# A change to a kernel

A Trainium2 kernel in Tile. Each change is traced through the code before it is run; then its result is given, and at the end why.

## The inputs

From the reference program:

~~~python
D_MODEL = 1024
BATCH = 1
SEQ = 2048
DEPTH = 2
DEC_BATCH = 1
DEC_SEQ = 32
PAST_LEN = 1024
CHUNK = 64
PLE_DIM = 256
D_BRANCH = D_MODEL // 2
CONV_A = 3
CONV_B = 31
C_HEADS = 4
C_CHUNK = 128
D_HEADS = 8
D_HEAD_DIM = D_BRANCH // D_HEADS
Q_BLOCK = 128
N_AB_LAYERS = (DEPTH + 1) // 2
N_CD_LAYERS = DEPTH // 2
AB_IN = 7 * D_BRANCH
CD_IN = 7 * D_BRANCH
EPS = 1e-6
kernel_name = 'hybrid_conv_sgmlp_stickbreak_stream_step'
_first_inputs = setup_inputs
_narrow_inputs = setup_inputs
~~~

The reference program's inputs, by name, type and shape:

~~~text
x_prompt: float32 [1, 2048, 1024]
x_sample: float32 [1, 32, 1024]
state_a_conv: float32 [1, 1, 2, 512]
state_b_conv: float32 [1, 1, 30, 512]
cache_d_k: float32 [1, 1, 1024, 8, 64]
cache_d_v: float32 [1, 1, 1024, 8, 64]
p_prompt: float32 [2, 1, 2048, 256]
p_sample: float32 [2, 1, 32, 256]
norm_g: float32 [2, 1024]
ple_gate: float32 [2, 1024, 1024]
ple_proj: float32 [2, 256, 1024]
ab_w_in: float32 [1, 1024, 3584]
a_conv_w: float32 [1, 3, 512]
b_conv_w: float32 [1, 31, 512]
b_ln_g: float32 [1, 512]
b_ln_b: float32 [1, 512]
ab_w_out: float32 [1, 1024, 1024]
cd_w_in: float32 [1, 1024, 3584]
c_ln_g: float32 [1, 512]
c_ln_b: float32 [1, 512]
c_ws: float32 [1, 4, 128, 128]
c_b: float32 [1, 4, 128]
cd_w_out: float32 [1, 1024, 1024]
final_g: float32 [1024]
~~~

## The kernel

This version passes the check below. Parts that the changes do not touch are left out, as marked.

~~~python
from collections import deque
from contextlib import ExitStack
import concourse.bass as bass
import concourse.tile as tile
from concourse import mybir
from concourse.masks import make_identity
F32 = mybir.dt.float32
F32R = mybir.dt.float32r
BF16 = mybir.dt.bfloat16
AF = mybir.ActivationFunctionType
ALU = mybir.AluOpType
PSUM = bass.MemoryType.PSUM
DRAM = bass.MemoryType.DRAM
P = 128
EPS = 1e-6
T = 2080
CW = (352, 352, 352, 352, 352, 320)
LC = (0, 352, 704, 0, 352, 704)
HC = ((0, 1, 2), (3, 4, 5))
HW_ = (1056, 1024)
HOFF = (0, 1056)
CMAX = 352
# ... lines 23 to 35 left out
K_NG, K_FG, K_CB, K_CA, K_BG, K_BB, K_CG, K_CBB = 0, 16, 24, 148, 160, 164, 168, 172
K_N = 176
# ... lines 38 to 56 left out
class Build:
    def __init__(self, tc, I, O):
        self.tc, self.nc, self.I, self.O = tc, tc.nc, I, O
        self.ready = set()
        self.lanes = []
        self.done_use = set()
        self.slots = {}
# ... lines 64 to 71 left out
    def need(self, *keys):
        n = 0
        for key in keys:
            while key not in self.ready:
                moved = bool(self.later)
                self.flush(True)
                moved |= self.pump()
                n += 1
                assert moved and n < 20000, f"nothing brings {key}"
    def drain(self, lane):
# ... lines 82 to 85 left out
    def lane(self, rate, *gens):
        l = Lane(rate)
        for g in gens:
            l.add(g)
        self.lanes.append(l)
        return l
# ... lines 92 to 102 left out
    def flush(self, all_=False):
        while self.later and (all_ or self.later[0][0] <= self.nstep):
            _, out, in_, key = self.later.popleft()
            self.nc.sync.dma_start(out, in_)
            if key is not None:
                self.ready.add(key)
    def split(self, hi, lo, src):
        self.nc.scalar.copy(hi, src)
        self.nc.vector.tensor_sub(lo, src, hi.bitcast(F32))
# ... lines 112 to 120 left out
    def tmp(self, tag, w, dt=F32, bufs=None):
        kw = {} if bufs is None else {"bufs": bufs}
        pool = self.tq if tag in ("sg", "zz") else self.tp
        t = pool.tile([P, CMAX], dt, tag=tag, name=tag, **kw)
        return t[:, :w]
    def plan(self, phases):
        steps, n = [], 0
        self.wsrc = []
        for ph, (half, srcs) in enumerate(phases):
# ... lines 130 to 139 left out
        for s, (ph, m, i, ci) in enumerate(steps):
            last[i] = s
            lastuse[(ph, ci)] = s
        self.steps = steps
        self.after = {}
# ... lines 145 to 149 left out
        self.wt, self.wf = {}, {}
# ... lines 151 to 154 left out
                t = self.wp.tile([P, 4, P], F32, tag="wf", name=f"wf{i}_{k}", bufs=2)
# ... lines 156 to 166 left out
    def run_phase(self, ph, epi, upto=99):
        nc = self.nc
        while self.steps and self.steps[0][0] == ph and self.steps[0][1] < upto:
            _, m, i, ci = self.steps.pop(0)
            self.need(("op", ph, ci))
            half = self.half_of[ph]
            c = HC[half][ci]
            w = CW[c]
            wt, x = self.wt[i], self.slots[(ph, ci)]
            self.pre(ph, m, c)
            ps = self.pm.tile([P, 512], F32, tag="mm", name="mm")[:, :w]
            n = 0
            for k in range(8):
                for a, b in ((0, 0), (0, 1), (1, 0)):
                    nc.tensor.matmul(ps, wt[:, a, k, :], x[:, b, k, :w], start=(n == 0), stop=(n == 23))
# ... lines 182 to 184 left out
            epi(m, c, w, ps)
            s = self.nstep
            self.nstep += 1
            for k in self.userel.get(s, ()):
                self.done_use.add(k)
                self.slots.pop(k)
            for i2 in self.after.get(s, ()):
                self.wconv(i2)
            self.flush()
            self.tick()
    def pre(self, ph, m, c):
        f = self.rowsrc.get(ph)
# ... lines 197 to 205 stand in the diff
        t = self.sp.tile([P, 2, 8, CMAX], F32R, tag="op", name=f"op{ph}_{ci}", bufs=3)
        self.slots[(ph, ci)] = t
        return t
    def prep_sbuf(self, ph, half, name):
        for ci in range(3):
            c = HC[half][ci]
            w = CW[c]
            while (ph - 1, ci) not in self.done_use:
                yield
            x = self.slot(ph, ci)
            for k in range(0, 8, 2):
                while (name, half, k, c) not in self.ready or (name, half, k + 1, c) not in self.ready:
                    yield
                src = self.R[:, k : k + 2, LC[c] : LC[c] + w]
                self.split(x[:, 0, k : k + 2, :w], x[:, 1, k : k + 2, :w], src)
                yield
            self.ready.add(("op", ph, ci))
    def prep_dram(self, ph, half, src, cond=None, norm=None):
        nc = self.nc
        pieces = [(ci, k) for ci in range(3) for k in range(0, 8, 2)]
        st = {}
# ... lines 227 to 269 stand in the diff
        self.rsqrt(out, ps, w)
    def start(self):
        nc, I = self.nc, self.I
        with ExitStack() as es:
            q = es.enter_context(self.tc.tile_pool(name="q0", bufs=1, reuse_waits="tile"))
            xl = {}
            def xload(c):
                t = q.tile([P, 8, CMAX], F32, tag="xs", name="xs", bufs=2)[:, :, : CW[c]]
                nc.sync.dma_start(t, I["x"][c][:, :, : CW[c]])
                xl[c] = t
            def stats():
                for c in range(6):
                    w = CW[c]
                    x = xl.pop(c)
# ... lines 284 to 290 stand in the diff
                        else:
                            nc.gpsimd.tensor_add(a, a, sq)
                        yield
                    nc.gpsimd.tensor_add(acc, a[:, 0], a[:, 1])
                    for _ in range(4):
                        yield
                    r = self.rp.tile([P, CMAX], F32, tag=f"r{c}", name=f"rstd0_{c}")[:, :w]
                    self.rstd[(0, c)] = r
                    self.rms(acc, r, w)
                    yield
                    if c < 3:
                        s = self.slot(0, c)
                        for k in range(0, 8, 2):
                            for d in range(2):
                                g = K_NG + k + d
                                nc.vector.scalar_tensor_tensor(
                                    out=x[:, k + d], in0=x[:, k + d], scalar=self.kc[:, g : g + 1], in1=r,
                                    op0=ALU.mult, op1=ALU.mult)
                            self.split(s[:, 0, k : k + 2, :w], s[:, 1, k : k + 2, :w], x[:, k : k + 2])
                            yield
                        self.ready.add(("op", 0, c))
                    if c + 2 < 6:
# ... lines 313 to 326 stand in the diff
                if n < len(seq):
                    l, c = seq[n]
                    f = q.tile([P, 2, CMAX], F32, tag="pf", name="pf", bufs=2)[:, :, : CW[c]]
                    nc.sync.dma_start(f, I["p"][l, c][:, :, : CW[c]])
                    pf[n] = f
            def pconv(n):
                if n < len(seq):
                    w = CW[seq[n][1]]
                    t = q.tile([P, 2, 2, CMAX], F32R, tag="pt", name="pt", bufs=2)
# ... lines 336 to 360 stand in the diff
                        self.tick()
                        if n == 8 and m == 0:
                            self.wload(0)
                        if n == 9 and m < 3:
                            self.wconv(m)
# ... lines 366 to 373 stand in the diff
        ph = 0 if half == 0 else 3
        q, R = self.l0p, self.R
        NP = 1024
        U, prod, sg = {}, {}, {}
        def segs(c, w, hist):
            lc = LC[c]
# ... lines 380 to 395 left out
        def pieces(hist):
# ... lines 397 to 399 left out
        def conv_b_dve(j):
            while ("u", j) not in self.ready:
                yield
            u = U[j]
            n = NP + 62 if half == 0 else NP
            acc = self.pacc.tile([P, 1536], F32, tag="acc", name="acc")
            wb = K_CB + 31 * j
            nc.vector.tensor_scalar(out=acc[:, :n], in0=u[:, 0:n], scalar1=self.kc[:, wb : wb + 1], scalar2=None, op0=ALU.mult)
            yield
            for t in range(1, 30):
                nc.vector.scalar_tensor_tensor(out=acc[:, :n], in0=u[:, t : t + n], scalar=self.kc[:, wb + t : wb + t + 1],
                                               in1=acc[:, :n], op0=ALU.mult, op1=ALU.add)
                yield
            for a, b, d in pieces(30):
                nc.vector.scalar_tensor_tensor(out=R[:, 4 + j, d : d + b - a], in0=u[:, 30 + a : 30 + b],
                                               scalar=self.kc[:, wb + 30 : wb + 31], in1=acc[:, a:b], op0=ALU.mult, op1=ALU.add)
            self.ready.add(("conv", j))
            yield
        def conv_b_pool(j):
            while ("u", j) not in self.ready:
                yield
            u = U[j]
            n = NP + 62 if half == 0 else NP
            wb = K_CB + 31 * j
            for a, b, d in pieces(30):
                nc.scalar.activation(R[:, 4 + j, d : d + b - a], u[:, a:b], AF.Copy, scale=self.kc[:, wb : wb + 1])
            yield
            for t in range(1, 31):
                f = q.tile([P, NP + 62], F32, tag="cv", name="cvt", bufs=2)
                nc.scalar.activation(f[:, :n], u[:, t : t + n], AF.Copy, scale=self.kc[:, wb + t : wb + t + 1])
                for a, b, d in pieces(30):
                    nc.gpsimd.tensor_add(R[:, 4 + j, d : d + b - a], R[:, 4 + j, d : d + b - a], f[:, a:b])
                yield
            self.ready.add(("conv", j))
            yield
        def conv_a(j):
# ... lines 436 to 438 left out
            f = q.tile([P, NP + 62], F32, tag="cv", name="cva", bufs=2)
            nc.vector.tensor_scalar(out=f[:, :n], in0=p[:, 0:n], scalar1=self.kc[:, wa : wa + 1], scalar2=None, op0=ALU.mult)
            nc.vector.scalar_tensor_tensor(out=f[:, :n], in0=p[:, 1 : 1 + n], scalar=self.kc[:, wa + 1 : wa + 2],
                                           in1=f[:, :n], op0=ALU.mult, op1=ALU.add)
# ... lines 443 to 452 stand in the diff
            for j in range(4):
                s = self.tmp("sg", w, bufs=self.nsg)
                nc.scalar.activation(s, v[:, j], AF.Sigmoid, bias=self.kc[:, K_BB + j : K_BB + j + 1], scale=self.kc[:, K_BG + j : K_BG + j + 1])
                nc.gpsimd.tensor_scalar(out=v[:, j], in0=v[:, j], scalar1=self.kc[:, K_BG + j : K_BG + j + 1],
                                        scalar2=self.kc[:, K_BB + j : K_BB + j + 1], op0=ALU.mult, op1=ALU.add)
                nc.gpsimd.tensor_mul(v[:, j], v[:, j], s)
                yield
            self.ready.add(("ln", half, c))
        def epi(m, c, w, ps):
            kind, j = AB_ORDER[m]
            col = LC[c]
            lastc = c == HC[half][2]
            if kind == "b_glu":
                s = self.tmp("sg", w, bufs=self.nsg)
                nc.scalar.activation(s, ps, AF.Sigmoid)
                sg[(j, c)] = s
            elif kind == "b_val":
                if j not in U:
                    U[j] = q.tile([P, NP + 92], F32, tag="u", name=f"u{j}", bufs=4)
                    init_row(U[j], j, 30, self.keep_b[:, j], I["sb"][:, j])
                s = sg.pop((j, c))
                for a, b, d in segs(c, w, 30):
                    nc.vector.tensor_mul(U[j][:, d : d + b - a], ps[:, a:b], s[:, a:b])
# ... lines 476 to 482 left out
            elif kind == "a_c":
                if j not in prod:
                    prod[j] = q.tile([P, NP + 36], F32, tag="prod", name=f"prod{j}", bufs=2)
                    init_row(prod[j], j, 2, self.keep_a[:, j], I["sa"][:, j])
                s = sg.pop((j, c))
                for a, b, d in segs(c, w, 2):
                    nc.vector.tensor_mul(prod[j][:, d : d + b - a], ps[:, a:b], s[:, a:b])
# ... lines 490 to 492 left out
            elif kind == "a_z":
                s = self.tmp("sg", w, bufs=self.nsg)
                nc.scalar.activation(s, ps, AF.Sigmoid)
                z = self.tmp("zz", w, bufs=2)
                nc.vector.tensor_mul(z, ps, s)
                nc.gpsimd.tensor_mul(R[:, j, col : col + w], R[:, j, col : col + w], z)
            elif kind == "a_b":
                nc.vector.tensor_mul(R[:, j, col : col + w], ps, R[:, j, col : col + w])
                self.ready.add(("cat", half, j, c))
            else:
                self.need(("ln", half, c))
                s = self.tmp("sg", w, bufs=self.nsg)
                nc.scalar.activation(s, ps, AF.Sigmoid)
                z = self.tmp("zz", w, bufs=2)
                nc.vector.tensor_mul(z, ps, s)
                nc.vector.tensor_mul(R[:, 4 + j, col : col + w], R[:, 4 + j, col : col + w], z)
                self.ready.add(("cat", half, 4 + j, c))
# ... lines 510 to 519 stand in the diff
        nc = self.nc
        def t(tag):
            return self.lp.tile([P, CMAX], F32, tag=tag, name=tag, bufs=2)[:, :w]
        a, b = t("l1"), t("l2")
# ... lines 524 to 529 stand in the diff
        nc.tensor.matmul(ps, self.on512, a, start=True, stop=True)
        for j in range(4):
            nc.vector.tensor_sub(v[:, j], v[:, j], ps)
        yield
        a = t("l1")
# ... lines 535 to 542 left out
        ps = self.stat_tile()[:, :w]
        nc.tensor.matmul(ps, self.on512, a, start=True, stop=True)
        r = t("l2")
        self.rsqrt(r, ps, w)
# ... lines 547 to 549 left out
    def out_proj(self, ph, half):
        nc, R = self.nc, self.R
        def epi(m, c, w, ps):
            col = LC[c]
            nc.vector.tensor_add(R[:, m, col : col + w], ps, self.rows.pop((ph, m, c)))
            self.ready.add(("h1", half, m, c))
        self.run_phase(ph, epi)
    def gate(self, ph, half, lay):
        nc, R = self.nc, self.R
        acc = {}
        def fin(c, w, a):
            for _ in range(2 if half == 1 and lay == 1 and c == 5 else 6):
                yield
            if lay == 0:
                r = self.rp.tile([P, CMAX], F32, tag=f"r{c}", name=f"rstd1_{c}")[:, :w]
                self.rstd[(1, c)] = r
                self.rms(a, r, w)
                self.ready.add(("rstd1", c))
                yield
                return
# ... lines 570 to 583 stand in the diff
            col = LC[c]
            row = R[:, m, col : col + w]
            s = self.tmp("sg", w, bufs=self.nsg)
            nc.scalar.activation(s, ps, AF.Sigmoid)
            nc.gpsimd.tensor_mul(s, s, self.rows.pop((ph, m, c)))
            nc.vector.tensor_add(row, row, s)
            if lay == 0:
                self.store(self.h2D[half][:, m, col : col + w], row, 1, ("h2", half, m, c))
            if c not in acc:
                acc[c] = self.tmp("acc", w, bufs=3)
                nc.scalar.activation(acc[c], row, AF.Square)
            else:
                t = self.tmp("zz", w, bufs=2)
                nc.scalar.activation(t, row, AF.Square)
                nc.gpsimd.tensor_add(acc[c], acc[c], t)
            if m == 7:
                self.lane(0.5, fin(c, w, acc[c]))
        self.run_phase(ph, epi)
    def l1_in(self, half, upto):
        nc, I, O = self.nc, self.I, self.O
        ph = 6 + half
        NP = 1024
        order = CD_ORDER[half]
        st = self.rows1
        hw = HW_[half]
        def finish_v(j, row):
            for b in range(2):
                at = self.pat.tile([P, 512], F32, tag="at", name="vt")
# ... lines 612 to 617 left out
                G = 2 * half + b
                self.store(self.vD[j][G], vs.bitcast(F32), 1, ("v", j, G))
                yield
            if half == 0:
                at = self.pat.tile([P, 512], F32, tag="at", name="vt")
# ... lines 623 to 626 left out
        def finish_kq(j, row, D, name):
            hi = None
            for l in range(2):
                t = self.dp.tile([P, NP], F32R, tag="hl", name="hl", bufs=2)
                if l == 0:
                    hi = t
# ... lines 633 to 638 left out
        def epi(m, c, w, ps):
# ... lines 640 to 642 left out
            if kind in ("d_v", "d_k", "d_q"):
                if (kind, j) not in st:
                    while len(self.fl.q) > 1:
                        self.fl.one()
                    st[(kind, j)] = self.dp.tile([P, hw], F32, tag="rw", name="rw", bufs=3)
                row = st[(kind, j)]
# ... lines 649 to 693 left out
    def ln_c(self, half, c):
# ... lines 695 to 700 left out
        for j in range(4):
            nc.scalar.activation(v[:, j], v[:, j], AF.Identity, bias=self.kc[:, K_CBB + j : K_CBB + j + 1],
                                 scale=self.kc[:, K_CG + j : K_CG + j + 1])
# ... lines 704 to 707 left out
    def mix(self, half):
# ... lines 709 to 713 left out
        for n, (b0, bn) in enumerate(blocks):
# ... lines 715 to 718 left out
            at = self.pat.tile([P, 512], F32, tag="at", name="ct")
# ... lines 720 to 725 left out
            at = self.pat.tile([P, 512], F32, tag="at", name="cm").rearrange("p (j t) -> p j t", j=4)
# ... lines 727 to 734 left out
    def sample(self):
        nc, I, q = self.nc, self.I, self.sap
        for g in range(2):
            kc, vc = {}, {}
            for j in (2 * g, 2 * g + 1):
                kc[j] = q.tile([P, 1024], F32, tag="kc", name="kc", bufs=2)
# ... lines 741 to 758 left out
            rev = keep[:, 1056::-1]
# ... lines 760 to 764 left out
            for b in range(0, 9, 4):
                at = self.pat.tile([P, 512], F32, tag="at", name="st")
# ... lines 767 to 787 left out
    def attention(self, groups):
# ... lines 789 to 791 left out
        kt, vt, qt, qn, carry = {}, {}, {}, {}, {}
# ... lines 793 to 799 left out
        def load(n):
            G, h, c = order[n]
            j, s = h // 2, h % 2
            kt[(G, h, c)] = t = q.tile([P, 512], F32R, tag="kt", name="kt", bufs=2)
            nc.sync.dma_start(t.bitcast(F32), self.kD[j][s, :, :, c * 512 : c * 512 + 512].rearrange("l d t -> (l d) t"))
            vt[(G, h, c)] = t = q.tile([P, 4, P], F32R, tag="vt", name="vt", bufs=4)
            nc.sync.dma_start(t.bitcast(F32), self.vD[j][c][:, :, s].rearrange("p b l d -> p b (l d)"))
        def loadq(G, h, p):
            j, s = h // 2, h % 2
            qn[(G, h, p)] = t = q.tile([P, 2, 256], F32R, tag="qt", name="qt", bufs=3)
            o = G * 512 + p * 256
# ... lines 811 to 845 stand in the diff
            off, parts = 0, []
            for kb in (2 * bank, 2 * bank + 1):
                o0 = off
                for i, bt in a:
                    if c == G and kb > i:
                        continue
                    nc.tensor.transpose(at[:, off : off + P], bt[:, kb * P : (kb + 1) * P], self.ident)
                    off += P
                parts.append((kb, o0, off - o0))
            t = q.tile([P, 2, 512], F32R, tag="aT", name="aT", bufs=3)
            self.split(t[:, 0, :off], t[:, 1, :off], at[:, :off])
            return t, parts
        pend = deque()
        def mul():
            n, bank, t, parts = pend.popleft()
            G, h, c, p = units[n]
            if (G, h) not in O:
                O[(G, h)] = self.po.tile([P, 512], F32, tag="o", name="o")
            o = O[(G, h)]
            final = c == 0 and bank == nbanks(n) - 1
            if final and p == 0:
                self.dzload(dz, G, h)
            for x, (kb, o0, w) in enumerate(parts):
                d = o[:, p * 256 + 256 - w : p * 256 + 256]
                for l in range(2):
                    nc.tensor.matmul(d, vt[(G, h, c)][:, kb], t[:, l, o0 : o0 + w],
                                     start=(c == G and p == 0 and bank == 0 and x == 0 and l == 0),
                                     stop=(final and p == 1 and x == 1 and l == 1))
            if final and p == 1:
                finish(n, O.pop((G, h)))
        def nbanks(n):
            G, h, c, p = units[n]
            return 2 if c < G else p + 1
# ... lines 879 to 888 left out
        A, O = {}, {}
        nu = len(units)
        for n in range(nu + 2):
            if n < nu:
                G, h, c, p = units[n]
                if n == 0:
                    while not all(k in self.ready for k in keys(*order[0])):
                        yield
                    loadq(G, h, 0)
                if n + 1 < nu and units[n + 1][0] == units[n + 1][2]:
                    x = units[n + 1]
                    while not all(k in self.ready for k in keys(*x[:3])):
                        yield
                    loadq(x[0], x[1], x[3])
                if p == 0:
                    want = min(n // 2 + 2, len(order))
                    while got < want:
                        ks = keys(*order[got])
                        if all(k in self.ready for k in ks):
                            load(got)
                            got += 1
                        elif got > n // 2:
                            break
# ... lines 912 to 935 stand in the diff
    def dzload(self, dz, G, h):
        j, s = h // 2, h % 2
        t = self.ap.tile([64, 512], F32, tag="dz", name="dz", bufs=1)
        self.nc.sync.dma_start(t, self.zD[j][64 * s : 64 * s + 64, G * 512 : G * 512 + 512])
        dz[(G, h)] = t
    def run(self):
        tc, nc, I = self.tc, self.nc, self.I
        es = ExitStack()
        def pool(name, side=None, space=None, stack=es):
            kw = {}
            if side is not None:
                kw["side"] = side
            if space is not None:
                kw["space"] = space
            return stack.enter_context(tc.tile_pool(name=name, bufs=1, reuse_waits="tile", **kw))
        with es:
            es.enter_context(tc.manual_schedule())
            dr = pool("dram", space=DRAM)
# ... lines 954 to 960 left out
            cp = pool("const")
            self.sp, self.wp, self.tp = pool("op"), pool("w"), pool("tmp")
            mst = ExitStack()
            self.pm = _Bufs((pool("pm", space=PSUM), 2), (pool("pmx", space=PSUM, side="right", stack=mst), 1))
            self.kc = cp.tile([P, K_N], F32, name="kc")
# ... lines 966 to 974 stand in the diff
            self.rstd, self.rows, self.rows1 = {}, {}, {}
            w0 = [I["win0"][m] for m in range(28)]
            ws = []
            for half in range(2):
                ws += [(half, w0), (half, [I["wout0"][m] for m in range(8)]), (half, [I["wg0"][m] for m in range(8)])]
            ix = {x: n for n, x in enumerate(CD_TILES)}
            for half in range(2):
                ws.append((half, [I["win1"][ix[x]] for x in CD_ORDER[half]]))
            for half in range(2):
                ws += [(half, [I["wout1"][m] for m in range(8)]), (half, [I["wg1"][m] for m in range(8)])]
            self.half_of = {n: x[0] for n, x in enumerate(ws)}
            self.plan(ws)
            for ci in range(3):
                self.done_use.add((-1, ci))
            def xrow(half):
                return lambda m, c: I["x"][c][:, m, : CW[c]]
            def drow(d):
# ... lines 992 to 1004 stand in the diff
                    ph = 3 * half
                    self.l0_in(half)
                    self.lane(1.0, self.prep_sbuf(ph + 2, half, "h1"))
                    self.out_proj(ph + 1, half)
                    if half == 0:
                        self.lane(1.0, self.prep_dram(
                            3, 1, lambda c, k: I["x"][c][:, k : k + 2, : CW[c]], norm=(K_NG, 0)))
# ... lines 1012 to 1021 stand in the diff
            self.idb, self.mk = self.l1c.tile([P, P], BF16, name="idb"), self.l1c.tile([P, P], BF16, name="mk")
            nc.vector.tensor_copy(self.idb, self.ident)
            nc.gpsimd.memset(self.mk, 0.0)
            nc.gpsimd.affine_select(out=self.mk, in_=self.mk, pattern=[[-1, P]], base=0, channel_multiplier=1,
                                    compare_op=ALU.is_gt, fill=-1e30)
            sst = ExitStack()
            self.l1c = pool("l1s", stack=sst)
# ... lines 1029 to 1037 left out
                nc.gpsimd.affine_select(out=s, in_=s, pattern=[[-1, 32]], base=0, channel_multiplier=1, compare_op=ALU.is_gt, fill=0.0)
            nc.gpsimd.tensor_scalar(out=self.sm1, in0=self.sm0, scalar1=-1.0, scalar2=1.0, op0=ALU.mult, op1=ALU.add)
            self.fl = Lane(0.5)
            self.dp = pool("dA", stack=dst)
            self.lane(1.0, self.prep_h2(7, 1))
# ... lines 1043 to 1048 stand in the diff
                                    compare_op=ALU.is_ge, fill=0.0)
            self.cb = self.cp.tile([P, 4, P], F32, name="cb")
            nc.sync.dma_start(self.cb, I["cb"])
            self.CV = self.cp.tile([P, 4, 1056], F32, name="CV")
            self.drain(self.fl)
            self.flush(True)
            dst.close()
            self.sap = pool("sample", stack=sst)
            sl = self.lane(0.25, self.sample())
            for c in HC[0]:
                self.lane(0.25, self.ln_c(0, c))
            self.lane(0.5, self.mix(0))
            self.l1_in(0, 99)
            self.drain(sl)
            self.flush(True)
            sst.close()
            for c in HC[1]:
                self.lane(0.25, self.ln_c(1, c))
            self.lane(0.5, self.mix(1))
            self.l1_in(1, 16)
            self.flush(True)
            cst.close()
            rst.close()
            self.pm.turn = self.pm.turn[:2]
            mst.close()
            self.po = _Bufs((self.po, 1), (pool("po2", space=PSUM), 1))
            dst = ExitStack()
# ... lines 1076 to 1082 stand in the diff
            self.drain(self.fl)
            self.flush(True)
            dst.close()
            rr = pool("R1")
            self.R = rr.tile([P, 8, 1056], F32, name="R1")
            at.rate = 2.4
            for half in range(2):
                ph = 8 + 2 * half
                self.lane(1.0, self.prep_sbuf(ph + 1, half, "h1"))
                self.out_proj(ph, half)
                if half == 0:
                    self.lane(1.0, self.prep_dram(10, 1, lambda c, k: self.catD[1][:, k : k + 2, LC[c] : LC[c] + CW[c]],
                                                  cond=lambda c, k: self.cat_ready(1, c, k)))
# ... lines 1096 to 1105 stand in the diff
            cond=lambda c, k: ("rstd1", c) in self.ready and all(("h2", half, m, c) in self.ready for m in (k, k + 1)),
            norm=(K_NG + 8, 1))
    def cat_ready(self, half, c, k):
        if k < 4:
            return all(("cat", half, m, c) in self.ready for m in (k, k + 1))
        a, b = LC[c], LC[c] + (CW[c] if c != 2 else 320)
# ... lines 1112 to 1116 left out
class _Bufs:
    def __init__(self, *pools):
        self.turn = [(p, n) for p, n in pools for _ in range(n)]
        self.i = 0
    def tile(self, shape, dt, tag, name):
        p, n = self.turn[self.i % len(self.turn)]
        self.i += 1
        return p.tile(shape, dt, tag=tag, name=name, bufs=n)
def kernel(**inputs):
# ... lines 1126 to 1170 left out
    I = {k[3:]: nc.dram_tensor(k, v.shape, mybir.dt.from_np(v.dtype), kind="ExternalInput").ap() for k, v in ins.items()}
    O = {k: nc.dram_tensor(f"out_{k}", s, F32, kind="ExternalOutput").ap() for k, s in outs.items()}
# ... lines 1173 to 1179 left out
    kp, ks = rows(g["dk"].reshape(512, T))
# ... lines 1181 to 1188 left out
~~~

## The check

Each version is built for the chip and then run in the instruction-level simulator with its race detector on. The run must end, and the outputs must be finite and agree with the reference within bounds. A version can fail by a data race, a semaphore race, a deadlock, NaN or inf, wrong values, a read of memory that it has not written, or a refusal by the build. The simulator fills memory that was never written with NaN and refuses most reads of bytes that still belong to an earlier tile. Tile gives a tile its slot at its first write; tiles of one tag take their slots in the order in which the code first writes them, while other ready work may be reordered; a deadlock over slots is found when the kernel is built.

## Change 1, to the kernel above

~~~diff
--- before.py
+++ after.py
@@ -197,9 +197,9 @@
         if f is None:
             return
         cur = (ph, m, c)
-        for q in [cur] + [(s[0], s[1], HC[self.half_of[s[0]]][s[3]]) for s in self.steps[:2]]:
+        for q in [cur] + [(s[0], s[1], HC[self.half_of[s[0]]][s[3]]) for s in self.steps[:1]]:
             if q not in self.rows and self.rowsrc.get(q[0]) is not None:
-                t = self.tmp("row", CW[q[2]], bufs=3)
+                t = self.tmp("row", CW[q[2]], bufs=2)
                 self.nc.sync.dma_start(t, self.rowsrc[q[0]](q[1], q[2]))
                 self.rows[q] = t
     def slot(self, ph, ci):
@@ -227,43 +227,47 @@
         def load(n):
             ci, k = pieces[n]
             c = HC[half][ci]
-            t = self.tp.tile([P, 2, CMAX], F32, tag="stg", name="stg", bufs=2)[:, :, : CW[c]]
+            t = self.tp.tile([P, 2, CMAX], F32, tag="stg", name="stg", bufs=3)[:, :, : CW[c]]
             nc.sync.dma_start(t, src(c, k))
             st[n] = t
-        ahead = 0
+        def scale(n):
+            ci, k = pieces[n]
+            g, lay = norm
+            r = self.rstd[(lay, HC[half][ci])]
+            for q in range(2):
+                nc.vector.scalar_tensor_tensor(
+                    out=st[n][:, q], in0=st[n][:, q], scalar=self.kc[:, g + k + q : g + k + q + 1], in1=r,
+                    op0=ALU.mult, op1=ALU.mult)
+        loaded = scaled = 0
         for n, (ci, k) in enumerate(pieces):
-            c = HC[half][ci]
-            w = CW[c]
-            while ahead < min(n + 2, len(pieces)):
-                ac, ak = pieces[ahead]
-                if cond is not None and not cond(HC[half][ac], ak):
-                    if ahead > n:
-                        break
-                    yield
-                    continue
-                load(ahead)
-                ahead += 1
-            if k == 0:
-                while (ph - 1, ci) not in self.done_use:
-                    yield
-                x = self.slot(ph, ci)
-            else:
-                x = self.slots[(ph, ci)]
-            yield
-            t = st.pop(n)
-            if norm is not None:
-                g, lay = norm
-                r = self.rstd[(lay, c)]
-                for q in range(2):
-                    nc.vector.scalar_tensor_tensor(
-                        out=t[:, q], in0=t[:, q], scalar=self.kc[:, g + k + q : g + k + q + 1], in1=r,
-                        op0=ALU.mult, op1=ALU.mult)
-            self.split(x[:, 0, k : k + 2, :w], x[:, 1, k : k + 2, :w], t)
+            w = CW[HC[half][ci]]
+            while loaded <= n or scaled <= n or (k == 0 and (ph - 1, ci) not in self.done_use):
+                if loaded < min(n + 3, len(pieces)) and (cond is None or cond(HC[half][pieces[loaded][0]], pieces[loaded][1])):
+                    load(loaded)
+                    loaded += 1
+                elif scaled < min(n + 2, loaded):
+                    if norm is not None:
+                        scale(scaled)
+                    scaled += 1
+                yield
+            x = self.slot(ph, ci) if k == 0 else self.slots[(ph, ci)]
+            t = st[n]
+            hi, lo = x[:, 0, k : k + 2, :w], x[:, 1, k : k + 2, :w]
+            nc.scalar.copy(hi, t)
+            if scaled <= n + 1 < loaded:
+                if norm is not None:
+                    scale(n + 1)
+                scaled = n + 2
+            nc.vector.tensor_sub(lo, t, hi.bitcast(F32))
+            st.pop(n)
+            if loaded < min(n + 4, len(pieces)) and (cond is None or cond(HC[half][pieces[loaded][0]], pieces[loaded][1])):
+                load(loaded)
+                loaded += 1
             if k == 6:
                 self.ready.add(("op", ph, ci))
             yield
     def stat_tile(self):
-        return self.pstat.tile([P, 512], F32, tag=self.stat_tag, name="stat")
+        return self.pat.tile([P, 512], F32, tag="at", name="stat")
     def rms(self, acc, out, w):
         ps = self.stat_tile()[:, :w]
         self.nc.tensor.matmul(ps, self.on1024, acc, start=True, stop=True)
@@ -284,7 +288,7 @@
                     acc = self.tmp("acc", w, bufs=3)
                     a = None
                     for k in range(0, 8, 2):
-                        sq = q.tile([P, 2, CMAX], F32, tag="sq", name="sq", bufs=3)[:, :, :w]
+                        sq = q.tile([P, 2, CMAX], F32, tag="sq", name="sq", bufs=2)[:, :, :w]
                         nc.scalar.activation(sq, x[:, k : k + 2], AF.Square)
                         if a is None:
                             a = sq
@@ -313,14 +317,12 @@
                         xload(c + 2)
                     yield
             pw = {}
-            def pweights(l):
-                t = q.tile([P, 2, 2, 1024], F32R, tag="pw", name="pw", bufs=1)
-                for k in range(2):
-                    for d in (0, 512):
-                        f = self.wp.tile([P, 4, P], F32, tag="wf", name="pwf", bufs=2).rearrange("p a b -> p (a b)")
-                        nc.sync.dma_start(f, I["wple"][l][:, k, d : d + 512])
-                        self.split(t[:, 0, k, d : d + 512], t[:, 1, k, d : d + 512], f)
-                pw[l] = t
+            def pweights(l, d):
+                t = q.tile([P, 2, 2, 512], F32R, tag="pw", name="pw", bufs=3)
+                f = q.tile([P, 2, 512], F32, tag="pwf", name="pwf", bufs=2)
+                nc.sync.dma_start(f, I["wple"][l][:, :, d : d + 512])
+                self.split(t[:, 0], t[:, 1], f)
+                pw[(l, d)] = t
             pf, pt = {}, {}
             seq = [(l, c) for l in range(2) for c in range(6)]
             def pload(n):
@@ -336,25 +338,27 @@
                     self.split(t[:, 0, :, :w], t[:, 1, :, :w], pf.pop(n))
                     pt[n] = t
             pload(0)
-            pweights(0)
+            pweights(0, 0)
             pconv(0)
+            pweights(0, 512)
             xload(0)
             pload(1)
             xload(1)
-            lane = self.lane(0.5, stats())
+            lane = self.lane(1.0, stats())
             for n, (l, c) in enumerate(seq):
                 w = CW[c]
-                t, wl = pt.pop(n), pw[l]
+                t = pt.pop(n)
                 pload(n + 2)
                 for mg in range(4):
-                    row = q.tile([P, 2, CMAX], F32, tag="prow", name="prow", bufs=3)[:, :, :w]
+                    row = q.tile([P, 2, CMAX], F32, tag="prow", name="prow", bufs=2)[:, :, :w]
                     for m4 in range(2):
                         m = mg * 2 + m4
                         ps = self.pm.tile([P, 512], F32, tag="mm", name="mm")[:, :w]
                         j = 0
                         for k in range(2):
+                            wl = pw[(l, 512 * (m // 4))]
                             for a, b in ((0, 0), (0, 1), (1, 0)):
-                                nc.tensor.matmul(ps, wl[:, a, k, m * P : (m + 1) * P], t[:, b, k, :w],
+                                nc.tensor.matmul(ps, wl[:, a, k, (m % 4) * P : (m % 4 + 1) * P], t[:, b, k, :w],
                                                  start=(j == 0), stop=(j == 5))
                                 j += 1
                         nc.scalar.copy(row[:, m4], ps)
@@ -366,8 +370,10 @@
                     nc.sync.dma_start(self.plD[l][c // 3][:, mg * 2 : mg * 2 + 2, LC[c] : LC[c] + w], row)
                     if mg == 0:
                         pconv(n + 1)
+                if n == 4:
+                    pweights(1, 0)
                 if n == 5:
-                    pweights(1)
+                    pweights(1, 512)
             self.drain(lane)
     def l0_in(self, half):
         nc, I, O = self.nc, self.I, self.O
@@ -443,10 +449,12 @@
             for a, b, d in pieces(2):
                 nc.vector.scalar_tensor_tensor(out=R[:, j, d : d + b - a], in0=p[:, 2 + a : 2 + b],
                                                scalar=self.kc[:, wa + 2 : wa + 3], in1=f[:, a:b], op0=ALU.mult, op1=ALU.add)
-        def ln_b(c):
+        def ln_b(c, wait):
             for j in range(4):
                 while ("conv", j) not in self.ready:
                     yield
+            for _ in range(wait):
+                yield
             w = CW[c]
             v = R[:, 4:8, LC[c] : LC[c] + w]
             yield from self.layernorm(v, w)
@@ -510,10 +518,10 @@
         for j in range(4):
             self.ready.discard(("u", j))
             self.ready.discard(("conv", j))
-        self.lane(0.6, *(conv_b_dve(j) for j in (1, 2, 3)))
-        self.lane(0.4, conv_b_pool(0))
+        self.lane(0.5, *(conv_b_dve(j) for j in (1, 3)))
+        self.lane(0.4, *(conv_b_pool(j) for j in (0, 2)))
         for c in HC[half]:
-            self.lane(0.25, ln_b(c))
+            self.lane(0.25, ln_b(c, 3 * (c % 3)))
         self.lane(1.0, self.prep_sbuf(ph + 1, half, "cat"))
         self.run_phase(ph, epi)
     def layernorm(self, v, w):
@@ -524,6 +532,7 @@
         nc.gpsimd.tensor_add(a, v[:, 0], v[:, 1])
         nc.gpsimd.tensor_add(b, v[:, 2], v[:, 3])
         nc.gpsimd.tensor_add(a, a, b)
+        yield
         yield
         yield
         ps = self.stat_tile()[:, :w]
@@ -570,14 +579,13 @@
             r = a
             self.rms(a, r, w)
             yield
+            o = HOFF[half] + LC[c]
             for k in range(0, 8, 2):
-                t = self.tp.tile([P, 2, CMAX], F32, tag="stg", name="yt", bufs=2)[:, :, :w]
+                t = R[:, k : k + 2, LC[c] : LC[c] + w]
                 for d in range(2):
                     g = K_FG + k + d
-                    nc.vector.scalar_tensor_tensor(
-                        out=t[:, d], in0=R[:, k + d, LC[c] : LC[c] + w], scalar=self.kc[:, g : g + 1], in1=r,
-                        op0=ALU.mult, op1=ALU.mult)
-                o = HOFF[half] + LC[c]
+                    nc.vector.scalar_tensor_tensor(out=t[:, d], in0=t[:, d], scalar=self.kc[:, g : g + 1], in1=r,
+                                                   op0=ALU.mult, op1=ALU.mult)
                 self.store(self.O["y"][:, k : k + 2, o : o + w], t, 0)
                 yield
         def epi(m, c, w, ps):
@@ -811,35 +819,31 @@
             for l in range(2):
                 for d in range(2):
                     nc.sync.dma_start(t[64 * d : 64 * d + 64, l].bitcast(F32), self.qD[j][s, l, :, o : o + 256])
-        def scores(n):
+        def scores(n, e):
             G, h, c, p = units[n]
-            res = []
+            if c == G and e == 0:
+                qt[p] = qn.pop((G, h, p))
+            i = 2 * p + e
+            N = 512 if c < G else P * (i + 1)
+            z = self.pz.tile([P, 512], F32, tag="z", name="z")
+            qq, kk = qt[p], kt[(G, h, c)]
+            nc.tensor.matmul(z[:, :N], qq[:, 0, e * P : e * P + P], kk[:, :N], start=True, stop=False)
+            nc.tensor.matmul(z[:, :N], qq[:, 1, e * P : e * P + P], kk[:, :N], start=False, stop=(c < G))
             if c == G:
-                qt[p] = qn.pop((G, h, p))
-            for i in (2 * p, 2 * p + 1):
-                N = 512 if c < G else P * (i + 1)
-                z = self.pz.tile([P, 512], F32, tag="z", name="z")
-                qq, kk, iq = qt[p], kt[(G, h, c)], (i % 2) * P
-                nc.tensor.matmul(z[:, :N], qq[:, 0, iq : iq + P], kk[:, :N], start=True, stop=False)
-                nc.tensor.matmul(z[:, :N], qq[:, 1, iq : iq + P], kk[:, :N], start=False, stop=(c < G))
-                if c == G:
-                    nc.tensor.matmul(z[:, N - P : N], self.idb, self.mk, start=False, stop=True)
-                kp = q.tile([P, 513], F32, tag="kp", name="kp", bufs=4)
-                nc.gpsimd.memset(kp[:, N : N + 1], 1.0)
-                bt = q.tile([P, 512], F32, tag="bt", name="bt", bufs=6)
-                res.append((i, N, z, kp, bt))
-            for i, N, z, kp, bt in res:
-                nc.scalar.activation(kp[:, :N], z[:, :N], AF.Sigmoid, scale=-0.125)
-            for i, N, z, kp, bt in res:
-                nc.scalar.activation(bt[:, :N], z[:, :N], AF.Sigmoid, scale=0.125)
-                rev = kp[:, N::-1]
-                init = 1.0 if c == G else carry[i]
-                nc.vector.tensor_tensor_scan(rev, rev, z[:, 0:1].to_broadcast([P, N + 1]), init, op0=ALU.mult, op1=ALU.bypass)
-                if c > 0:
-                    carry[i] = q.tile([P, 1], F32, tag=f"cr{i}", name="cr", bufs=2)
-                    nc.vector.tensor_copy(carry[i], kp[:, 0:1])
-                nc.gpsimd.tensor_mul(bt[:, :N], bt[:, :N], kp[:, 1 : N + 1])
-            return [(i, bt) for i, N, z, kp, bt in res]
+                nc.tensor.matmul(z[:, N - P : N], self.idb, self.mk, start=False, stop=True)
+            kp = q.tile([P, 513], F32, tag="kp", name="kp", bufs=4)
+            nc.gpsimd.memset(kp[:, N : N + 1], 1.0)
+            bt = q.tile([P, 512], F32, tag="bt", name="bt", bufs=6)
+            nc.scalar.activation(kp[:, :N], z[:, :N], AF.Sigmoid, scale=-0.125)
+            nc.scalar.activation(bt[:, :N], z[:, :N], AF.Sigmoid, scale=0.125)
+            rev = kp[:, N::-1]
+            init = 1.0 if c == G else carry[i]
+            nc.vector.tensor_tensor_scan(rev, rev, z[:, 0:1].to_broadcast([P, N + 1]), init, op0=ALU.mult, op1=ALU.bypass)
+            if c > 0:
+                carry[i] = q.tile([P, 1], F32, tag=f"cr{i}", name="cr", bufs=2)
+                nc.vector.tensor_copy(carry[i], kp[:, 0:1])
+            nc.gpsimd.tensor_mul(bt[:, :N], bt[:, :N], kp[:, 1 : N + 1])
+            return i, bt
         def turn(n, bank, a):
             G, h, c, p = units[n]
             at = self.pat.tile([P, 512], F32, tag="at", name="at")
@@ -912,24 +916,16 @@
                         else:
                             yield
             m = n - 2
-            if m >= 0:
-                pend.append((m, 0) + turn(m, 0, A[m]))
-                yield
-            if n < nu:
-                if len(pend) > 2:
-                    mul()
-                A[n] = scores(n)
-                yield
-            if m >= 0 and nbanks(m) == 2:
+            for e in range(2):
+                if n < nu:
+                    A.setdefault(n, []).append(scores(n, e))
+                if m >= 0 and e < nbanks(m):
+                    pend.append((m, e) + turn(m, e, A[m]))
+                yield
                 while len(pend) > 2:
                     mul()
-                pend.append((m, 1) + turn(m, 1, A[m]))
-                yield
-                while len(pend) > 2:
-                    mul()
-                yield
-            if m >= 0:
-                A.pop(m)
+                yield
+            A.pop(m, None)
         while pend:
             mul()
             yield
@@ -966,9 +962,8 @@
             nc.sync.dma_start(self.kc, I["kc"])
             self.ident = cp.tile([P, P], F32, name="ident")
             make_identity(nc, self.ident)
-            self.on1024, self.on512 = cp.tile([P, P], F32, name="on1024"), cp.tile([P, P], F32, name="on512")
+            self.on1024 = cp.tile([P, P], F32, name="on1024")
             nc.gpsimd.memset(self.on1024, 1.0 / 1024)
-            nc.gpsimd.memset(self.on512, 1.0 / 512)
             self.eps = cp.tile([P, 1], F32, name="eps")
             nc.gpsimd.memset(self.eps, EPS)
             self.keep_b, self.keep_a = cp.tile([P, 4, 30], F32, name="keep_b"), cp.tile([P, 4, 2], F32, name="keep_a")
@@ -992,13 +987,15 @@
                 return lambda m, c: d[:, m, LC[c] : LC[c] + CW[c]]
             self.rowsrc = {1: xrow(0), 4: xrow(1), 2: drow(self.plD[0][0]), 5: drow(self.plD[0][1]),
                            8: drow(self.h2D[0]), 10: drow(self.h2D[1]), 9: drow(self.plD[1][0]), 11: drow(self.plD[1][1])}
+            self.pat = _Bufs((pool("pat", space=PSUM), 2))
             rst = ExitStack()
             self.rp = pool("rstd", side="right", stack=rst)
             with ExitStack() as l0:
-                self.pacc, self.pstat = pool("pacc", space=PSUM, stack=l0), _Bufs((pool("pst", space=PSUM, stack=l0), 2))
-                self.stat_tag = "st"
+                self.pacc = pool("pacc", space=PSUM, stack=l0)
                 self.start()
                 self.l0p, self.lp = pool("l0", stack=l0), pool("ln0", stack=l0)
+                self.on512 = self.lp.tile([P, P], F32, name="on512")
+                nc.gpsimd.memset(self.on512, 1.0 / 512)
                 self.R = self.l0p.tile([P, 8, 1056], F32, name="R0")
                 self.tq, self.nsg = self.l0p, 4
                 for half in range(2):
@@ -1012,10 +1009,7 @@
                     else:
                         self.lane(1.0, self.prep_h2(6, 0))
                     self.gate(ph + 2, half, 0)
-                self.need(("rstd1", 5))
-            self.pz, self.pat = _Bufs((pool("pz", space=PSUM), 2)), _Bufs((pool("pat", space=PSUM), 2))
-            self.po = pool("po", space=PSUM)
-            self.pstat, self.stat_tag = self.pat, "at"
+            self.pz, self.po = _Bufs((pool("pz", space=PSUM), 2)), pool("po", space=PSUM)
             dst = ExitStack()
             self.l1c = pool("l1c")
             self.tq, self.nsg = self.l1c, 2
@@ -1043,6 +1037,8 @@
             self.l1_in(0, 12)
             cst = ExitStack()
             self.cp, self.lp = pool("c", side="right", stack=cst), pool("ln1", side="right", stack=cst)
+            self.on512 = self.lp.tile([P, P], F32, name="on512")
+            nc.gpsimd.memset(self.on512, 1.0 / 512)
             self.wT = self.cp.tile([P, 4, P], F32, name="wT")
             nc.sync.dma_start(self.wT, I["wT"])
             nc.gpsimd.affine_select(out=self.wT, in_=self.wT, pattern=[[0, 4], [1, P]], base=0, channel_multiplier=-1,
@@ -1076,7 +1072,7 @@
             self.dp = pool("dB", stack=dst)
             ast = ExitStack()
             self.ap = pool("attn", side="right", stack=ast)
-            at = self.lane(1.5, self.attention((0, 1)), self.attention((2, 3)))
+            at = self.lane(1.5, self.attention((0, 1, 2, 3)))
             self.lane(1.0, self.prep_dram(8, 0, lambda c, k: self.catD[0][:, k : k + 2, LC[c] : LC[c] + CW[c]],
                                           cond=lambda c, k: self.cat_ready(0, c, k)))
             self.l1_in(1, 99)
@@ -1096,10 +1092,11 @@
                 self.gate(ph + 1, half, 1)
                 if half == 0:
                     self.drain(at)
+                    self.flush(True)
+                    ast.close()
             while self.lanes:
                 self.pump()
             self.flush(True)
-            ast.close()
     def prep_h2(self, ph, half):
         return self.prep_dram(
             ph, half, lambda c, k: self.h2D[half][:, k : k + 2, LC[c] : LC[c] + CW[c]],
~~~

### Trace

1. Inventory, in diff order.
- `pre`: row lookahead 2→1, tag `row` bufs 3→2.
- `prep_dram`: `stg` bufs 2→3, loads and scales run ahead.
- `stat_tile`: always `pat`, tag `at`.
- `start`: `sq` 3→2, `pw` split into half tiles with 3 bufs, new `pwf`, `prow` 3→2, stats rate 1.0.
- `l0_in`: conv 2 moves from DVE to ACT/Pool; `ln_b` staggered; one more yield in `layernorm`.
- `gate` lay 1: scales R in place, stores from R.
- `attention`: one score tile at a time, turns interleaved.
- `run`: `on512` in `lp`, `pat` opened early, `need(("rstd1", 5))` removed, one attention generator, `ast` closed earlier.

2. PSUM banks. In l0: `pm` 2, `pmx` 1, `pat` 2, and `pacc` [P,1536] fp32, 6 KiB = 3. Sum 8. After l0: 3 + 2 + `pz` 2 + `po` 1 = 8. After `mst.close()` one bank goes to `po2`. It fits throughout.

3. `row`. `self.steps.pop(0)` precedes `pre`, so `self.steps[:1]` is the next step. Live: current and next, two slots. The next row's slot belonged to the previous step, whose reader was issued in that step's `epi`. No later reader is awaited.

4. `prep_dram` counts. At n=0: load 0, 1, 2 (`loaded < n + 3`), with scaling up to 2. Piece 0 is split, piece 1 is scaled only if `scaled <= n + 1 < loaded`, then load 3 reuses piece 0's slot after its `tensor_sub`. Middle n=5: 5, 6, 7 live, then 8. Last n=11: `min(..., 12)` stops loads. `scaled` never exceeds n+2, so nothing is scaled twice or skipped. Without `norm` it only counts.

5. Can two generators share three `stg` slots and lock up? Phase 7's could hold three tiles until phase 6 is used, while phase 6's still needs loads. This matters because the removed `need` used to pump. If steps run c inside m, the last three steps of phase 5 let generator 6 do at least n=0, 1, 2, loading through at least 5. Generator 7 is created afterwards and its `cond` needs `("rstd1", 3)`, set only after six yields of `fin`, a lane of rate 0.5. Generator 6 issues its last load at n=8, six advances after n=2. `fin` has made one or two advances by then and needs seven in all, so it gets there around n=8 or 9. Generator 7 issues one load per advance, and its loads would have to slip in early to lock the tag. The margin covers that. Elsewhere: 3 ends before 6 starts, 7's operands are all used before 8's lane starts, and 8 is done before 10.

6. Does work outliving l0 touch closed pools? `fin` of lay 0 uses `acc` (`tp`), `rp`, `on1024`, `pat`. `rms` already runs in `start`, before `lp` and `tq` exist, so its hidden `rsqrt` cannot need them. The h2 stores from R0 are deferred: the argument is 1, and `run_phase` raises `nstep` before `self.flush()`, which issues entries `<= self.nstep`. The body of `store` is left out; if the argument is a step delay, the last row goes out in its own step, before the pool closes.

7. `pw`. Slots: (0,0), (0,512), then (1,0) after n=4 in the third. (1,512) after n=5 takes (0,0)'s slot, whose last matmul was at n=5. Shapes `t[:, 0]` and `f` are both [P,2,512]; `(m % 4) * P` stays below 512. Each key is written before its read.

8. `sq` with two slots: `a` keeps one, the others cycle through the second after each Pool add. The next c's first tile takes the free one. Fine.

9. Conv 2 on ACT/Pool writes `R[:, 6]` at its first tap, earlier than the DVE version. In half 1, all readers of half 0's R are already issued by `gate`, and the stores went out as in step 6. `cvt` is used up before each yield. The operands are SBUF for Pool, so legal.

10. `layernorm` holds `l1` (two slots) across yields in three lanes. Starts are at 0, 3, 6 and the first read is three advances later. At 6, lane c1 issues its read before lane c2 takes the slot. The second half's yields are left out; the stagger leaves less overlap than starting together.

11. `on512` is written by memset after each `lp` opens, before layernorm in either era.

12. `gate` in place: all m of column c are final at m==7, and phase 9's operand was already split. Could half 1's `out_proj` overwrite R before the y store? Attention has 8·2·(1+2+3+4)=160 units, about 640 advances at four yields. Groups 2 and 3 alone are 112 units. `drain(at)` may have hundreds left, and `fin` needs about twelve. `drain`'s body is left out; `need` pumps all lanes. The new `self.flush(True)` issues only the stores still queued; whether `fin` has issued its y stores in time is left to the lanes.

13. Attention buffers. `bt`: A[n-2], A[n-1] and A[n] give six; the seventh follows `turn(n-2, 1)`. `aT`: two pending plus one is three, then `mul`. `vt`: at even n both pending entries are of n-3, so chunks n/2-2 to n/2+1 are live, four. `kt`: two. `z` and `kp` are consumed within `scores`. `qt`: two plus one. `qt[p]` is set at e=0, before e=1 reads it. `mul` order, hence start flags, is unchanged.

14. One generator over four groups blocks on group 2's keys before finishing group 1's last units. Those keys come from phase 7, which needs no attention output. No cycle.

15. `ast.close()` follows drain and flush; later code uses `tp`, `sp`, R1 only.

16. SBUF: `q0` grows by 16384 − 5632 bytes, `tp` by 1408. `wt` bufs and several pools are left out, so the total cannot be formed. The moved `on512` and trimmed bufs offset some.

17. No failing line was found. The riskiest new access is the y store straight from R, which `fin` must issue before phase 10 overwrites that part of R. Next come `stg` sharing, gated by `("rstd1", c)`, and unseen space. The forecast is a pass.

Verdict before the run: it passes the check (chance of passing: 75 in 100).

### Result

The version passed the check.

## Why change 1 passed

A near version deadlocked:

~~~text
DeadlockException: Deadlock detected!
Tile yt_26961 (needed by I-26962, InstTensorScalarPtr from kernel.py::586) is waiting for a slot of tag 'stg' of pool 'tmp' (bufs=3); all of that tag's slots are held by stg_26887, stg_26897, stg_26907.
Tile mm_27081 (needed by I-27082, InstMatmult from kernel.py::181) is waiting for a slot of tag 'mm' (without tag= or offset=, a tile's tag is its name) of pool 'pm' (bufs=2); all of that tag's slots are held by mm_26994, mm_27036.
If the tiles on a line above must be live at the same time, raise bufs= for their tag or give some of them another tag.
  line 1170, in kernel: with tile.TileContext(nc) as tc:
~~~

From that version to this one:

~~~diff
--- before.py
+++ after.py
@@ -580,12 +580,11 @@
             self.rms(a, r, w)
             yield
+            o = HOFF[half] + LC[c]
             for k in range(0, 8, 2):
-                t = self.tp.tile([P, 2, CMAX], F32, tag="stg", name="yt", bufs=3)[:, :, :w]
+                t = R[:, k : k + 2, LC[c] : LC[c] + w]
                 for d in range(2):
                     g = K_FG + k + d
-                    nc.vector.scalar_tensor_tensor(
-                        out=t[:, d], in0=R[:, k + d, LC[c] : LC[c] + w], scalar=self.kc[:, g : g + 1], in1=r,
-                        op0=ALU.mult, op1=ALU.mult)
-                o = HOFF[half] + LC[c]
+                    nc.vector.scalar_tensor_tensor(out=t[:, d], in0=t[:, d], scalar=self.kc[:, g : g + 1], in1=r,
+                                                   op0=ALU.mult, op1=ALU.mult)
                 self.store(self.O["y"][:, k : k + 2, o : o + w], t, 0)
                 yield
@@ -1094,8 +1093,9 @@
                 if half == 0:
                     self.drain(at)
+                    self.flush(True)
+                    ast.close()
             while self.lanes:
                 self.pump()
             self.flush(True)
-            ast.close()
     def prep_h2(self, ph, half):
         return self.prep_dram(
~~~

The easiest place to break is the shared tag `stg`. After each piece `prep_dram` loads again (`loaded < min(n + 4, len(pieces))`) and yields, so all three slots can hold pieces whose readers are emitted later.

In the near version `fin` of `gate` took its output from the same tag: `tag="stg", name="yt", bufs=3`. The message shows the result: `yt_26961`, needed by an `InstTensorScalarPtr`, waits while `stg_26887`, `stg_26897` and `stg_26907` hold every slot. Likely these are phase 10 pieces, the only `prep_dram` lane that can overlap a layer-1 `fin`. Their `tensor_sub` readers are on VectorE, behind the blocked write, and `tc.manual_schedule()` keeps that written order. `mm_27081` waits too, likely on accumulators whose VectorE readers are stuck behind the blocked `yt` write.

This version writes `t = R[:, k : k + 2, LC[c] : LC[c] + w]` in place, so `fin` needs no `stg` slot and the cycle has no edge. The price is that the y stores read R, which phase 10 overwrites. In-place scaling without `self.flush(True)` after `self.drain(at)`: not run.

The rule, from the message and the code: under `tc.manual_schedule()`, a tile must not wait for slots whose releasing instructions stand behind its own first write on the same engine.

On a chip. No chip run of this version is shown, and a pass in the simulator leaves that open.

The trace in hindsight. Steps 12 and 17 take up the in-place store. No step says that leaving `stg` removes the cycle with phase 10's loads; step 5 counts only generators against each other.

Step 5 is false in "7's operands are all used before 8's lane starts": `self.l1_in(1, 99)` runs phase 7 after that lane is added. Generator 7's loads, rather than its operands' uses, are what must be over.

Step 5's "around n=8 or 9" and step 12's "hundreds left" rest on left-out `Lane`, `drain` and step order. In the near run `yt_26961` stands 33 ids before `mm_26994`, so that margin is not shown. Step 15 is false in "later code uses `tp`, `sp`, R1 only": the second half's `gate` also takes `sg` and `zz` from `self.tq`, which the printed lines set to the `l1c` pool, and the steps use weight and PSUM pools; none of these is opened on `ast`, so its conclusion stands. Steps 6, 10 and 16 also lean on left-out lines; the pass settles build space and ordering for this version in the checker.

To carry over. When a generator is changed to hold every slot of a tag across its yields, list each other user of that tag, and check whether its first write can be emitted before the holders' last readers on the same in-order engine. If the user is moved in place instead, check that its stores are issued before the buffer is overwritten.
